# A change to a kernel

A Trainium2 kernel in raw Bass. Each change is traced through the code before it is run; then its result is given, and at the end why.

## The inputs

From the reference program:

~~~python
D_MODEL = 1024
BATCH = 1
SEQ = 512
DEPTH = 2
DEC_BATCH = 8
DEC_SEQ = 1
PAST_LEN = 4096
PAGE_SIZE = 128
A_HEADS = 8
A_NOPE = 64
A_ROPE = 32
A_V = 64
A_Q_LORA = 384
A_KV_LORA = 256
ROPE_BASE = 10000.0
ATT_BLOCK = 128
SM_SCALE = (A_NOPE + A_ROPE) ** -0.5
B_HEADS = 4
B_DK = 128
B_DV = 128
B_CHUNK = 16
C_WIDTH = D_MODEL
C_KERNEL = 3
D_FF = ((8 * D_MODEL // 3 + 127) // 128) * 128
RMS_EPS = 1e-6
N_AB_LAYERS = (DEPTH + 1) // 2
N_C_LAYERS = DEPTH // 2
AB_SPLITS = (A_Q_LORA, A_KV_LORA, A_ROPE, B_HEADS * B_DK, B_HEADS * B_DK, B_HEADS * B_DV, B_HEADS * B_DV)
AB_IN = A_Q_LORA + A_KV_LORA + A_ROPE + 2 * B_HEADS * B_DK + 2 * B_HEADS * B_DV
AB_MIX = A_HEADS * A_V + B_HEADS * B_DV
kernel_name = 'hybrid_mla_hgrn2_shortconv_macaron_step'
_drawn_inputs = setup_inputs
def setup_inputs(seed: int = 0) -> dict:
    key = jax.random.key(seed)
    ks = jax.random.split(key, 24)
    f32 = jnp.float32
    n_pages = PAST_LEN // PAGE_SIZE
    n_pool = (DEC_BATCH * n_pages * 5) // 4
    def w(k, shape, fan_in):
        return jax.random.normal(k, shape, f32) * (fan_in ** -0.5)
    def gain(k, shape):
        return 1.0 + 0.05 * jax.random.normal(k, shape, f32)
    page_table = jax.random.permutation(ks[6], n_pool)[:DEC_BATCH * n_pages].reshape(DEC_BATCH, n_pages).astype(jnp.int32)
    return {
        'x_prompt': jax.random.normal(ks[0], (BATCH, SEQ, D_MODEL), f32),
        'x_sample': jax.random.normal(ks[1], (DEC_BATCH, DEC_SEQ, D_MODEL), f32),
        'cache_ckv': jax.random.normal(ks[2], (N_AB_LAYERS, n_pool, PAGE_SIZE, A_KV_LORA), f32),
        'cache_kpe': jax.random.normal(ks[3], (N_AB_LAYERS, n_pool, PAGE_SIZE, A_ROPE), f32),
        'state_hgrn': 0.5 * jax.random.normal(ks[4], (N_AB_LAYERS, DEC_BATCH, B_HEADS, B_DK, B_DV), f32),
        'state_conv': jax.random.normal(ks[5], (N_C_LAYERS, DEC_BATCH, C_KERNEL - 1, C_WIDTH), f32),
        'page_table': page_table,
        'norm_g': gain(ks[7], (DEPTH, 3, D_MODEL)),
        'final_norm_g': gain(ks[8], (D_MODEL,)),
        'w_ffn_gate': w(ks[9], (DEPTH, 2, D_MODEL, D_FF), D_MODEL),
        'w_ffn_up': w(ks[10], (DEPTH, 2, D_MODEL, D_FF), D_MODEL),
        'w_ffn_down': w(ks[11], (DEPTH, 2, D_FF, D_MODEL), D_FF),
        'w_in_ab': w(ks[12], (N_AB_LAYERS, D_MODEL, AB_IN), D_MODEL),
        'g_q_lora': gain(ks[13], (N_AB_LAYERS, A_Q_LORA)),
        'g_kv_lora': gain(ks[14], (N_AB_LAYERS, A_KV_LORA)),
        'w_uq': w(ks[15], (N_AB_LAYERS, A_Q_LORA, A_HEADS * (A_NOPE + A_ROPE)), A_Q_LORA),
        'w_ukv': w(ks[16], (N_AB_LAYERS, A_KV_LORA, A_HEADS * (A_NOPE + A_V)), A_KV_LORA),
        'hgrn_lower_bound': 0.1 * jax.random.normal(ks[17], (DEPTH + 1, B_HEADS * B_DK), f32),
        'g_hgrn_out': gain(ks[18], (N_AB_LAYERS, B_DV)),
        'w_out_ab': w(ks[19], (N_AB_LAYERS, AB_MIX, D_MODEL), AB_MIX),
        'w_in_c': w(ks[20], (N_C_LAYERS, D_MODEL, 3 * C_WIDTH), D_MODEL),
        'w_conv_c': w(ks[21], (N_C_LAYERS, C_KERNEL, C_WIDTH), C_KERNEL),
        'w_out_c': w(ks[22], (N_C_LAYERS, C_WIDTH, D_MODEL), C_WIDTH),
    }
def setup_inputs(seed=0):
    import zlib
    import numpy as np
    out = dict(_drawn_inputs(seed))
    spreads = {}
    factors = {'cache_ckv': 2.826, 'cache_kpe': 5.191, 'g_q_lora': 8.0}
    for name, (base, spread) in spreads.items():
        noise = np.random.default_rng([zlib.crc32(name.encode()), seed]).standard_normal(out[name].shape)
        drawn = base * np.exp(spread * noise) if base else spread * noise
        out[name] = jnp.asarray(drawn.astype(out[name].dtype))
    for name, factor in factors.items():
        out[name] = (out[name] * factor).astype(out[name].dtype)
    return out
~~~

## The kernel

This version passes the check below. Parts that the changes do not touch are left out, as marked.

~~~python
from contextlib import ExitStack
import numpy as np
import concourse.bass as bass
from concourse import mybir
from concourse.alu_op_type import AluOpType as ALU
F32 = mybir.dt.float32
F32R = mybir.dt.float32r
I32 = mybir.dt.int32
ACT = mybir.ActivationFunctionType
AX = mybir.AxisListType
P = 128
D_MODEL, SEQ, BATCH_D, D_FF = 1024, 512, 8, 2816
NT = SEQ + BATCH_D
# ... lines 14 to 16 left out
HEADS, NOPE, ROPE, VDIM, Q_LORA, KV_LORA = 8, 64, 32, 64, 384, 256
QC, CC = Q_LORA // P, KV_LORA // P
BH, DK = 4, 128
CHUNK = 16
PAGE, PAGES, POOL = 128, 32, 320
SM_SCALE = (NOPE + ROPE) ** -0.5
EPS = 1e-6
NEG = -1e30
UNIT = 8 * P
# ... lines 26 to 30 left out
C_CQ, C_CKV, C_KPE, C_F, C_Q, C_I, C_G = 0, 3, 5, 6, 10, 14, 18
UQ_UNITS, UKV_UNITS = 3, 2
# ... lines 33 to 37 left out
U0, G0 = {}, {}
_u = _g = 0
for _name, _units, _groups in PHASES:
    U0[_name], G0[_name] = _u, _g
    _u, _g = _u + _units, _g + _groups
N_UNITS = _u
BLOCKS = SEQ // P
CH_BLK = P // CHUNK
ROWG = 2
RG = P // ROWG
CH_ROW = CH_BLK // ROWG
HG = BH * BLOCKS
JOB = 2
SK = 3
SR = (KV_LORA + ROPE) // SK
S_W = SK * P
RING = 8
COLG = 4
CG = P // COLG
JOBS_SEQ = PAGES // JOB
# ... lines 58 to 60 left out
LAG = JOBS_SEQ + 4
# ... lines 62 to 67 left out
C_IDENT, C_ONES, C_ROPE, C_CAUSAL, C_INTRA, C_CHUNK, C_EPS, C_SEL, C_EVEN, C_ODD, C_DIAG, C_W = 0, 128, 256, 776, 904, 1032, 1036, 1037, 1165, 1166, 1167, 1175
G_NORM, G_FINAL, G_Q, G_KV, G_LB, G_OUT, G_CONV, G_W = 0, 48, 56, 59, 61, 73, 74, 98
def build(nc, dram):
    ctx = ExitStack()
    with ctx:
        sems = {}
        def S(name):
            if name not in sems:
                sems[name] = ctx.enter_context(nc.semaphore(name))
            return sems[name]
# ... lines 78 to 86 left out
        raw = [tile(f"raw{i}", [P, 8, P]) for i in range(3)]
# ... lines 88 to 91 left out
        at_r = top[0]
        r = tile("r", [P, NT])
        cst = tile("cst", [P, C_W])
        gain = tile("gain", [P, G_W])
# ... lines 96 to 99 left out
        k_pe = tile("k_pe", [P, NT])
# ... lines 101 to 109 left out
        def tiles_at(start, *specs):
            out = []
            for name, shape, *dt in specs:
                out.append(tile(name, shape, dt[0] if dt else F32, offset=start))
                start += (int(np.prod(shape[1:])) * 4 + 31) // 32 * 32
            assert start <= nc.sbuf_usable_end, (name, start, nc.sbuf_usable_end)
            return out
# ... lines 117 to 128 stand in the diff
        qe = z_q[:, :, 0:SEQ]
        z_f, lgf = tiles_at(R(36), ("z_f", [P, BH, NT]), ("lgf", [P, BH, SEQ]))
        squares, = tiles_at(R(40), ("squares", [P, 4, NT]))
        z_mla, = tiles_at(R(44), ("z_mla", [P, QC + CC + 1, NT]))
        ckv = z_mla[:, QC:QC + CC, :]
# ... lines 134 to 136 left out
        prob_c, = tiles_at(at_r, ("prob_c", [P, 4, P]))
        def z_col(u):
            if u < C_F:
# ... lines 140 to 158 stand in the diff
        mx_p, sum_p, mx_h, mx_m, row_t, weight, shift, row_sum, inv0, inv1, mx_row, f_s, k_s, o_ss, o_fac = tiles_at(
            at_e + COLG * JOB * S_W * 4, ("mx_p", [P, 2, BLOCKS]), ("sum_p", [P, 2, 2, BLOCKS]),
            *[(n, [P, 2]) for n in ("mx_h", "mx_m", "row_t", "weight")], *[(n, [P, 1]) for n in ("shift", "row_sum", "inv0", "inv1")], ("mx_row", [P, CG]),
# ... lines 162 to 167 left out
        ckv_s, o_sb, mx_rep, p_own0, p_own1, own_s = tiles_at(
# ... lines 169 to 175 left out
        bank = [ctx.enter_context(nc.psum_tensor(f"bank{i}", [P, 512], F32)) for i in range(8)]
        ident = cst[:, C_IDENT:C_IDENT + P]
# ... lines 178 to 182 left out
        def split_hi(n0, step=None):
# ... lines 184 to 189 left out
        def split_lo(n0, step=None):
# ... lines 191 to 193 left out
            nc.vector.tensor_tensor(w_lo[slot][:], raw[slot][:], w_hi[slot][:], ALU.subtract).then_inc(S("w_lo_done"), 1)
# ... lines 195 to 201 left out
        def multiply_half(slot, g, hf, hi, lo, k0, chunks, first, last, wait_chunk=None):
# ... lines 203 to 212 left out
        def multiply(slot, g, hi, lo, k0, chunks, first, last, wait_chunk=None):
# ... lines 214 to 216 left out
            nc.tensor.wait_ge(S("w_lo_done"), n + 1)
        def group_free(g):
            nc.tensor.wait_ge(S("drained"), 2 * g - 4)
# ... lines 220 to 277 left out
                    nc.vector.tensor_copy(t1[:, half[hf]], pair_at(g, hf)).then_inc(S("drained"), 1)
# ... lines 279 to 299 left out
        def o_block(h, b):
            return slice(b * P, (b + 1) * P)
        def tri(b):
            return b * (b + 1) // 2
        score_at = [bank[0][:, 0:P], bank[0][:, P:3 * P], bank[1][:, 0:3 * P], bank[2][:, 0:4 * P]]
# ... lines 305 to 316 stand in the diff
            return min(SLOTS, 96 + (t + 1) * (SLOTS - 96) // PROMPT_SLOTS_IN)
        def prompt_at(t):
# ... lines 319 to 332 left out
        Q_S_STEPS = SK + 2
        GATES = 6
# ... lines 335 to 353 left out
        def page_numbers(eng, k, jobs):
            _, values = nc.values_load_multi_w_load_instructions(
# ... lines 356 to 359 left out
        def _(sp):
            def stream(n_first, n_end):
                with sp.Fori(0, (n_end - n_first) // 3) as i:
                    for k in range(3):
# ... lines 364 to 369 stand in the diff
                sp.dma_start(x[:, c:c + 2, :], dram["x"][:, c:c + 2, :]).then_inc(S(f"x_loaded{c}"), 16)
            for n in range(1, 3):
# ... lines 372 to 374 left out
            n_mid = U0["uq"] // 3 * 3
            n_cache = -(-(U0["ab_out"] + 3) // 3) * 3
            stream(3, n_mid)
            sp.wait_ge(S("pages_ready"), 1)
# ... lines 379 to 385 stand in the diff
                    if k % 4 == 0:
# ... lines 387 to 395 stand in the diff
                    sp.wait_ge(S("y_ready"), KC * hf + d + 2)
                    sp.dma_start(dram["y"][:, d:d + 2, half[hf]], x[:, d:d + 2, half[hf]]).then_inc(S("y_stored"), 16)
            sp.wait_ge(S("y_stored"), 16 * KC)
        @block.gpsimd
        def _(pool):
# ... lines 401 to 408 left out
            def state_in(b):
                pool.dma_start(st[b][:], dram["state"][b]).then_inc(S(f"st_loaded{b // HALF_B}"), 16)
            quads = [0]
            def pages_to(end):
                while quads[0] < S_JOBS // COLG and COLG * quads[0] + LAG - 5 < end:
                    numbers = page_numbers(pool, COLG * quads[0], 3)
                    for j in range(3):
                        load_job(pool, "v", COLG * quads[0] + j, numbers[j])
                    quads[0] += 1
            pool.wait_ge(S("gates_ready"), GATES)
            for i in range(3):
# ... lines 420 to 450 stand in the diff
            pool.wait_ge(S("conv_kept"), 2 * KC)
            pool.dma_start(dram["conv_p"], c_tail[:]).then_inc(S("conv_stored"), 16)
# ... lines 453 to 458 left out
        def _(act):
            def prefetch(n, step=None):
                if n + 3 < N_UNITS:
                    split_hi(n + 3, step)
# ... lines 463 to 553 left out
            def queries():
                n0, g0 = U0["uq"], G0["uq"]
                for h in range(HEADS):
                    for hf in range(2):
# ... lines 558 to 562 left out
                        act.activation(q_t[0:NOPE, h, half[hf]], pair(g0 + h, hf)[0:NOPE, :], ACT.Copy).then_inc(S("q_nope"), 1)
                        act.wait_ge(S("drained"), 2 * g0 + n + 1)
# ... lines 565 to 572 stand in the diff
                    if k < S_JOBS and k % JOBS_SEQ == 9:
                        keep_scores(k // JOBS_SEQ, 0)
                    if JOBS_SEQ <= k < S_JOBS + JOBS_SEQ:
                        softmax(k // JOBS_SEQ - 1, k % JOBS_SEQ + 1)
                at_slot[0] = max(at_slot[0], end)
# ... lines 578 to 605 left out
            def hgrn():
# ... lines 607 to 611 left out
                def squared(m):
                    h, b = divmod(m, BLOCKS)
# ... lines 614 to 621 stand in the diff
                        keep(m + 2)
                    sample_to(after_hgrn(m, 0))
# ... lines 624 to 656 stand in the diff
                act.wait_ge(S("st_stored"), 16 * BATCH_D)
                for j in range(HEADS // 2):
# ... lines 659 to 668 left out
            def prompts():
                def prompt(i, t):
                    if 5 <= t < 9:
# ... lines 672 to 675 left out
                        act.activation(query_block(i, b).rearrange("p a k -> p (a k)"), score_at[b], ACT.Exp,
                                       bias=mx_p[:, 1, b:b + 1], scale=SM_SCALE, accum_out=sum_p[:, i % 2, 0, b:b + 1]) \
# ... lines 678 to 748 left out
        def _(dve):
            def prefetch(n, step=None):
                if n + 3 < N_UNITS:
                    split_lo(n + 3, step)
# ... lines 753 to 820 left out
            def ab_in():
# ... lines 822 to 829 left out
                def gates(u):
# ... lines 831 to 849 left out
                        dve.tensor_copy(f_s[:], z_f[:, :, SEQ:NT]).then_inc(S("f_kept"), 1)
                        dve.tensor_scalar(k_s[:], z_f[:, :, SEQ:NT], -1.0, 1.0, ALU.mult, ALU.add).then_inc(S("f_kept"), 1)
# ... lines 852 to 857 left out
                        dve.tensor_tensor(t1[pe_rows, :], z_mla[pe_rows, C_KPE, :], cst[pe_rows, C_ROPE:C_ROPE + NT], ALU.mult).then_inc(S("k_pe_step"), 1)
                        dve.tensor_tensor(t2[pe_rows, :], z_mla[sw_rows, C_KPE, :], cst[sw_rows, C_ROPE:C_ROPE + NT], ALU.mult).then_inc(S("k_pe_step"), 1)
                        dve.wait_ge(S("k_pe_step"), 2)
                        dve.tensor_tensor(k_pe[pe_rows, :], t1[pe_rows, :], t2[pe_rows, :], ALU.add).then_inc(S("k_pe_step"), 1)
# ... lines 862 to 875 left out
                        dve.tensor_scalar(z_f[:, :, 0:SEQ], z_f[:, :, 0:SEQ], -1.0, 1.0, ALU.mult, ALU.add).then_inc(S("gates_ready"), 1)
                        dve.wait_ge(S("exp_cum"), 1)
                        dve.tensor_copy(decay[:], lgf[:].rearrange(by_chunk, t=CHUNK)[:, :, :, CHUNK - 1]).then_inc(S("gates_ready"), 1)
                    if u in (17, 18):
# ... lines 880 to 882 left out
                        dve.tensor_tensor(t[:], z_f[:, :, 0:SEQ], t[:], ALU.mult).then_inc(S("gates_ready"), 1)
                    if u == 19:
# ... lines 885 to 890 stand in the diff
                    prefetch(n0 + u)
                    gates(u)
            def queries():
                n0, g0 = U0["uq"], G0["uq"]
                pe_rows = slice(NOPE, NOPE + ROPE)
                def rotated(n):
                    dve.wait_ge(S("q_moved"), n + 1)
                    h, cols = n // 2, half[n % 2]
                    dve.tensor_tensor(q_t[pe_rows, h, cols], t1[pe_rows, cols], t2[pe_rows, cols], ALU.add).then_inc(S("q_ready"), 1)
                for h in range(HEADS):
                    for hf in range(2):
# ... lines 902 to 906 left out
                        if n >= 2:
                            dve.wait_ge(S("q_ready"), n - 1)
                        dve.tensor_tensor(t1[NOPE:P, half[hf]], pair(g0 + h, hf)[NOPE:P, :],
# ... lines 910 to 932 stand in the diff
                dve.wait_ge(S("q_lat_mm"), 1)
                for c in range(SK):
                    rows = slice(0, min(SR, KV_LORA - c * SR))
                    dve.tensor_copy(q_s[rows, :, c, 0:HEADS].rearrange("p b h -> p h b"),
                                    X_BANK[rows, c * HB:(c + 1) * HB].rearrange("p (h b) -> p h b", h=HEADS)).then_inc(S("q_s_ready"), 1)
# ... lines 938 to 989 left out
            def sample_to(end):
                for k in range(at_slot[0], end):
                    if k == 5:
                        dve.wait_ge(S("own_mm"), 1)
                        dve.tensor_copy(own_s[0:HEADS, :], X_BANK[0:HEADS, 0:BATCH_D]).then_inc(S("own_kept"), 1)
                        dve.tensor_copy(self_row[0:BATCH_D, :], X_BANK[0:BATCH_D, 256:256 + CC * P]).then_inc(S("own_kept"), 1)
                    if k < S_JOBS and k % JOBS_SEQ == 8:
                        half_max(k // JOBS_SEQ, 0)
                    if JOBS_SEQ <= k < S_JOBS + JOBS_SEQ:
                        softmax(k // JOBS_SEQ - 1, k % JOBS_SEQ + 1)
                    if k >= LAG + JOBS_SEQ:
                        result((k - LAG) // JOBS_SEQ - 1, (k - LAG) % JOBS_SEQ + JOBS_SEQ)
                at_slot[0] = max(at_slot[0], end)
            def hgrn():
                chunk_mask = cst[:, C_CHUNK:C_CHUNK + CH_ROW]
                intra = cst[:, C_INTRA:C_INTRA + P].bitcast(I32)
                def masked(m):
# ... lines 1007 to 1011 left out
                    if m >= 3:
                        dve.wait_ge(S("o_mm"), m - 2)
# ... lines 1014 to 1022 stand in the diff
                    dve.scalar_tensor_tensor(kd[:, h, o_block(h, b)], O_BANK[:, 0:P], cst[:, C_EVEN:C_EVEN + 1], z_q[:, h, o_block(h, b)],
                                             op0=ALU.mult, op1=ALU.add).then_inc(S("o_kept"), 1)
                for m in range(HG):
                    h, b = divmod(m, BLOCKS)
                    dve.wait_ge(S("state_mm"), m + 1)
                    for c in range(CH_BLK):
# ... lines 1029 to 1038 left out
                            dve.tensor_copy(to, kv).then_inc(S("state_step"), 1)
                        else:
                            dve.wait_ge(S("state_step"), e)
                            dve.scalar_tensor_tensor(to, s_ring[:, e % (2 * CH_BLK), :], decay[:, h, CH_BLK * b + c:CH_BLK * b + c + 1],
                                                     kv, op0=ALU.mult, op1=ALU.add).then_inc(S("state_step"), 1)
# ... lines 1044 to 1100 stand in the diff
                dve.wait_ge(S("mix_lo_done"), BH)
                for t in range(BLOCKS):
                    if t < BLOCKS - 1:
# ... lines 1104 to 1165 left out
                            dve.tensor_tensor(to[:, half[hf]], pair(g + u, hf), r[:, half[hf]], ALU.mult).then_inc(S("drained"), 1)
# ... lines 1167 to 1244 left out
        def _(pe):
# ... lines 1246 to 1444 left out
            def sample_to(end):
                for k in range(at_slot[0], end):
                    if k == 4:
                        own_scores()
                    if k < S_JOBS and k % COLG == COLG - 1:
                        scores(k // COLG)
                    if LAG <= k < LAG + S_JOBS and (k - LAG) % COLG == COLG - 1:
                        values((k - LAG) // COLG)
                    if JOBS_SEQ <= k < S_JOBS + JOBS_SEQ:
                        softmax(k // JOBS_SEQ - 1, k % JOBS_SEQ + 1)
                    if k >= LAG + JOBS_SEQ:
                        result((k - LAG) // JOBS_SEQ - 1, (k - LAG) % JOBS_SEQ + JOBS_SEQ)
                at_slot[0] = max(at_slot[0], end)
            def hgrn():
                def block_scores(m):
                    h, b = divmod(m, BLOCKS)
                    if m >= 2:
                        pe.wait_ge(S("kv_kept"), m - 1)
                        pe.wait_ge(S("att_masked"), m - 1)
                    nc.tensor.transpose(bank[m % 2][:, 0:P], kd[:, h, o_block(h, b)], ident)
                    nc.tensor.transpose(bank[m % 2][:, P:2 * P], z_i[:, h, o_block(h, b)], ident)
                    mm(bank[m % 2][:, 2 * P:3 * P], ke[:, h, o_block(h, b)], qe[:, h, o_block(h, b)], start=True, stop=True) \
                        .then_inc(S("att_mm"), 1)
                def outer(m):
                    pe.wait_ge(S("v_blocks"), m + 1)
                    if m:
                        pe.wait_ge(S("state_step"), CH_BLK * m)
                    for k in range(ROWG):
                        rows = slice(k * RG, (k + 1) * RG)
                        last = mm(bank[2 + k][:], kdv[m % 3][rows, 0, :], v_blk[m % 2][rows, :, :], start=True, stop=True)
                    last.then_inc(S("state_mm"), 1)
                pe.wait_ge(S("gates_ready"), GATES)
                pe.wait_ge(S("drained"), 2 * (G0["uq"] + HEADS))
# ... lines 1478 to 1517 stand in the diff
                            last = mm(bank[3][CG * h:CG * (h + 1), 0:P], q_bd[:, h, b * CG:(b + 1) * CG], st[b][:, h, :],
                                      start=b == 0, stop=b == BATCH_D - 1)
                    if late:
                        last.then_inc(S("os_mm"), 1)
                for n, units_of in enumerate(STATE_SETS):
# ... lines 1523 to 1531 left out
                        outputs(0)
                    for u in range(len(units_of)):
# ... lines 1534 to 1550 stand in the diff
                pe.wait_ge(S("ckv_lo_done"), 1)
                pe.wait_ge(S("o_step"), BH + 1)
# ... lines 1553 to 1660 left out
    c_q, c_kv, k_pe, q_b, f_b, i_b, g_b = np.split(w_in, cuts, axis=1)
    uq = i["w_uq"][0].reshape(Q_LORA, HEADS, NOPE + ROPE)
    uq = np.concatenate([uq, np.roll(uq[:, :, NOPE:], ROPE // 2, axis=2)], axis=2)
    uq = uq.reshape(QC, P, HEADS, P).transpose(2, 0, 1, 3).reshape(UQ_UNITS, 8, P, P).transpose(0, 2, 1, 3).reshape(UQ_UNITS, P, UNIT)
# ... lines 1665 to 1668 left out
    stream = (ffn_units(i, 0, 0) + [units(t) for t in (c_q, c_kv, rope_columns(k_pe), f_b, q_b, i_b, g_b)] + [uq, ukv]
              + [units(i["w_out_ab"][0])] + ffn_units(i, 0, 1) + ffn_units(i, 1, 0) + [c_in, units(i["w_out_c"][0])]
              + ffn_units(i, 1, 1))
    w = np.concatenate(stream)
    assert w.shape[0] == N_UNITS
    gain = np.zeros((P, G_W), np.float32)
# ... lines 1675 to 1681 left out
    cst = np.zeros((P, C_W), np.float32)
# ... lines 1683 to 1712 left out
OUTS = {"y": (P, KC, NT), "ckv": (P, CC, NT), "k_pe": (ROPE, NT), "state_p": (P, BH, P), "state_s": (BATCH_D, P, BH, P),
# ... lines 1714 to 1720 left out
    dram = {k[3:]: nc.dram_tensor(k, a.shape, mybir.dt.from_np(a.dtype), kind="ExternalInput").ap() for k, a in arrays.items()}
    for k, shape in OUTS.items():
        dram[k] = nc.dram_tensor(f"out_{k}", shape, F32, kind="ExternalOutput").ap()
    build(nc, dram)
    got = run_bass_kernel_spmd(nc, [arrays], core_ids=[0]).results[0]
    y, ckv, k_pe, state_p, state_s, conv_p, conv_s = (got[f"out_{k}"] for k in OUTS)
    y = y.transpose(2, 1, 0).reshape(NT, D_MODEL)
    ckv = ckv.transpose(2, 1, 0).reshape(NT, KV_LORA)
    k_pe = k_pe.T
# ... lines 1730 to 1734 left out
~~~

## The check

Each version is built for the chip and then run in the instruction-level simulator with its race detector on. The run must end, and the outputs must be finite and agree with the reference within bounds. A version can fail by a data race, a semaphore race, a deadlock, NaN or inf, wrong values, a read of memory that it has not written, or a refusal by the build. The simulator fills memory that was never written with NaN and refuses most reads of bytes that still belong to an earlier tile. The race detector takes semaphore waits and drains, with what follows from them, as order. Queue order serves between TensorE's matmuls and transposes, except in the row-tile case below; on another engine it does not order a compute instruction's write after an earlier compute instruction's read, whatever the distance. It also counts as data races, when nothing orders them, two engines on one PSUM bank and 32-partition quadrant, reads included; two matmuls from different row tiles of one tiling mode into one bank and quadrant; and two Pool instructions in which different Q7 cores both read or both write the same 16 partitions, the cores being counted from each operand's start partition. A wait on an engine's compute instruction covers its earlier compute instructions. Most reads of SBUF or PSUM bytes last written under another tensor's name are refused, padding included.

## Change 1, to the kernel above

~~~diff
--- before.py
+++ after.py
@@ -117,12 +117,11 @@
         def R(n):
             return at_h + n * TOK
         q_t, = tiles_at(R(0), ("q_t", [P, HEADS, NT]))
+        st = tiles_at(R(8), *[(f"st{b}", [P, BH, P]) for b in range(BATCH_D)])
         v_raw = tiles_at(R(8), *[(f"v_raw{i}", [P, JOB, KV_LORA]) for i in range(RING)])
-        w_uk, = tiles_at(R(8) + 4 * JOB * KV_LORA * 4, ("w_uk", [NOPE, HEADS, KV_LORA]))
         assert RING * JOB * KV_LORA * 4 <= 8 * TOK
         z_i, kd = tiles_at(R(16), ("z_i", [P, BH, NT]), ("kd", [P, BH, SEQ]))
         z_g, ke = tiles_at(R(24), ("z_g", [P, BH, NT]), ("ke", [P, BH, SEQ]))
-        st4, st5, st6, st7 = tiles_at(R(28), *[(f"st{i}", [P, BH, P]) for i in range(4, BATCH_D)])
         m_hi, m_lo = tiles_at(R(16), ("m_hi", [P, KC, NT], F32R), ("m_lo", [P, KC, NT], F32R))
         z_q, = tiles_at(R(32), ("z_q", [P, BH, NT]))
         v_t, = tiles_at(R(32), ("v_t", [P, BLOCKS, HEADS * VDIM]))
@@ -140,19 +139,18 @@
                 return z_mla[:, u, :]
             return (z_f, z_q, z_i, z_g)[(u - C_F) // BH][:, (u - C_F) % BH, :]
         work = R(36)
-        kdv0, kdv1, kdv2, att0, att1, att2, v_blk0, v_blk1, s_ring, s_fin, st0, st1, self_row, q_s, own_k, o_lat, decay, p_own_c = tiles_at(
+        kdv0, kdv1, kdv2, att0, att1, att2, v_blk0, v_blk1, s_ring, s_fin, kv_pad, os_sb, os_sq, self_row, q_s, own_k, o_lat, decay, p_own_c = tiles_at(
             work, *[(f"kdv{i}", [P, 2, P]) for i in range(3)], *[(f"att{i}", [P, P]) for i in range(3)],
             *[(f"v_blk{i}", [P, CH_ROW, P]) for i in range(2)], ("s_ring", [P, 2 * CH_BLK, P]), ("s_fin", [P, BH, P]),
-            *[(f"st{i}", [P, BH, P]) for i in range(2)], ("self_row", [P, CC * P]), ("q_s", [P, BATCH_D, SK, CG]),
+            ("kv_pad", [P, 2, BH, CG]), ("os_sb", [P, P]), ("os_sq", [P, P]), ("self_row", [P, CC * P]), ("q_s", [P, BATCH_D, SK, CG]),
             ("own_k", [P, SK, BATCH_D]), ("o_lat", [P, CC, HEADS, BATCH_D]), ("decay", [P, BH, SEQ // CHUNK]),
             ("p_own_c", [P, BATCH_D, BATCH_D]))
         kdv, att, v_blk = [kdv0, kdv1, kdv2], [att0, att1, att2], [v_blk0, v_blk1]
         at_blk = work + 3 * 2 * P * 4 + 3 * P * 4
-        st2, st3, v_bd, q_bd = tiles_at(at_blk, ("st2", [P, BH, P]), ("st3", [P, BH, P]), ("v_bd", [P, BATCH_D, P]),
-                                        ("q_bd", [P, BH, BATCH_D * CG]))
-        assert 2 * BH * P == 2 * CH_ROW * P and BATCH_D * P + BH * BATCH_D * CG == 2 * CH_BLK * P
-        st = [st0, st1, st2, st3, st4, st5, st6, st7]
-        kv_pad, ks_t, os_sb = tiles_at(work, ("kv_pad", [P, 2, BH, CG]), ("ks_t", [P, P]), ("os_sb", [P, P]))
+        v_bd, q_bd = tiles_at(at_blk + 2 * BH * P * 4, ("v_bd", [P, BATCH_D, P]), ("q_bd", [P, BH, BATCH_D * CG]))
+        w_uk, = tiles_at(at_blk + 2 * BH * P * 4, ("w_uk", [NOPE, HEADS, KV_LORA]))
+        assert BH * P == CH_ROW * P and BATCH_D * P + BH * BATCH_D * CG == 2 * CH_BLK * P == HEADS * KV_LORA
+        ks_t, vs_t = tiles_at(at_r, ("ks_t", [P, P]), ("vs_t", [P, P]))
         k_t, prob = tiles_at(work, ("k_t", [P, HEADS, SEQ]), ("prob", [P, 10, P]))
         assert (HEADS * SEQ + 10 * P) * 4 <= 23040 and work + 23040 + 5632 <= R(50)
         s_raw = tiles_at(at_e, *[(f"s_raw{i}", [P, JOB, S_W]) for i in range(COLG)])
@@ -305,12 +303,14 @@
         S_BANK, V_BANK, X_BANK, O_BANK = bank[4], bank[5], bank[6], bank[7]
         STATE_SETS = (((0, 0), (1, 0), (2, 0)), ((3, 0), (0, 1), (1, 1)), ((2, 1), (3, 1)))
         HALF_B = BATCH_D // 2
+        def after_state(u):
+            return u + 2
         def after_hgrn(m, part):
-            return 4 * m + part + 1
-        def after_state(u):
-            return 65 + u + 1
+            return 9 + 4 * m + part + 1
         def after_norm(n):
             return 73 + n + 1
+        def after_sample_mix(n):
+            return 81 + n + 1
         def after_kv(s):
             return 84 + s
         def after_prompt(t):
@@ -364,6 +364,9 @@
                         sp.wait_ge(S("w_lo_done"), 3 * i + (n_first + k - 2))
                         sp.dma_start(raw[k][:].rearrange("p c m -> p (c m)"), dram["w"][3 * i + (n_first + k)]) \
                             .then_inc(S(f"w_loaded{k}"), 16)
+            def load(n):
+                sp.wait_ge(S("w_lo_done"), n - 2)
+                sp.dma_start(raw[n % 3][:].rearrange("p c m -> p (c m)"), dram["w"][n]).then_inc(S(f"w_loaded{n % 3}"), 16)
             sp.dma_start(gain[:], dram["gain"]).then_inc(S("gain_loaded"), 16)
             sp.dma_start(raw[0][:].rearrange("p c m -> p (c m)"), dram["w"][0]).then_inc(S("w_loaded0"), 16)
             for c in range(0, KC, 2):
@@ -379,7 +382,9 @@
             numbers = page_numbers(sp, 0, COLG)
             for k in range(COLG):
                 load_job(sp, "s", k, numbers[k])
-            stream(n_mid, n_cache)
+            stream(n_mid, n_cache - 3)
+            load(n_cache - 3)
+            load(n_cache - 2)
             sp.wait_ge(S("half_done"), 2 * U0["ukv"])
             for k in range(COLG, S_JOBS + LAG):
                 if k < S_JOBS:
@@ -387,9 +392,10 @@
                         numbers = page_numbers(sp, k, 4)
                     load_job(sp, "s", k, numbers[k % 4])
                 if k >= LAG and (k - LAG) % 4 == 3:
-                    if k - LAG == RING - 1:
-                        sp.wait_ge(S("q_lat_mm"), 1)
+                    if k - LAG == COLG - 1:
+                        sp.wait_ge(S("st_stored"), 16 * BATCH_D)
                     load_job(sp, "v", k - LAG, page_numbers(sp, k - LAG, 1)[0])
+            load(n_cache - 1)
             stream(n_cache, N_UNITS)
             for hf in range(2):
                 for d in range(0, KC, 2):
@@ -420,31 +426,22 @@
                 pool.memset(att[i][:], 0.0).then_inc(S("att_zeroed"), 1)
             pool.wait_ge(S("half_done"), 2 * U0["uq"])
             pool.dma_start(w_uk[:], dram["w_uk"]).then_inc(S("w_uk_loaded"), 16)
-            pages_to(LAG - 4)
-            pool.wait_ge(S("ckv_stored"), 16)
-            pool.wait_ge(S("q_s_ready"), Q_S_STEPS)
-            state_in(0)
-            state_in(1)
+            for b in range(BATCH_D):
+                state_in(b)
             pool.wait_ge(S("q_lat_mm"), 1)
+            pool.memset(q_bd[:], 0.0).then_inc(S("q_cleared"), 1)
+            pool.wait_ge(S("s_step"), BH * HALF_B)
+            for b in range(HALF_B):
+                pool.dma_start(dram["state_s"][b], st[b][:]).then_inc(S("st_stored"), 16)
+            pool.wait_ge(S("s_step"), BH * BATCH_D)
+            pool.wait_ge(S("os_mm"), 1)
+            for b in range(HALF_B, BATCH_D):
+                pool.dma_start(dram["state_s"][b], st[b][:]).then_inc(S("st_stored"), 16)
+            pool.wait_ge(S("st_stored"), 16 * BATCH_D)
             for m in range(HG):
                 pages_to(after_hgrn(m, 3))
             pool.wait_ge(S("final_kept"), BH)
-            pool.wait_ge(S("o_mm"), HG)
-            state_in(2)
-            state_in(3)
-            pool.memset(q_bd[:], 0.0).then_inc(S("q_cleared"), 1)
-            pool.wait_ge(S("o_squared"), HG)
-            for b in range(HALF_B, BATCH_D):
-                state_in(b)
             pool.dma_start(dram["state_p"], s_fin[:]).then_inc(S("s_fin_stored"), 16)
-            pages_to(after_state(3))
-            pool.wait_ge(S("s_step"), BH * HALF_B)
-            for b in range(HALF_B):
-                pool.dma_start(dram["state_s"][b], st[b][:]).then_inc(S("st_stored"), 16)
-            pages_to(after_state(7))
-            pool.wait_ge(S("s_step"), BH * BATCH_D)
-            for b in range(HALF_B, BATCH_D):
-                pool.dma_start(dram["state_s"][b], st[b][:]).then_inc(S("st_stored"), 16)
             pages_to(SLOTS)
             pool.wait_ge(S("s_done"), BATCH_D * QUADS)
             pool.dma_start(w_uv[:], dram["w_uv"]).then_inc(S("w_uv_loaded"), 16)
@@ -565,8 +562,8 @@
                         if n >= 2:
                             act.wait_ge(S("q_ready"), n - 1)
                         act.activation(t2[NOPE:NOPE + ROPE, half[hf]], t1[NOPE + ROPE:P, half[hf]], ACT.Copy).then_inc(S("q_moved"), 1)
-                    if h in (2, 5, 7):
-                        prefetch(n0 + (2, 5, 7).index(h))
+                    if h in (2, 5):
+                        prefetch(n0 + (2, 5).index(h))
             at_slot = [0]
             def sample_to(end):
                 for k in range(at_slot[0], end):
@@ -614,8 +611,24 @@
                     act.wait_ge(S("o_kept"), m + 1)
                     act.activation(ke[:, h, o_block(h, b)], kd[:, h, o_block(h, b)], ACT.Square, accum_out=o_ss[:, m:m + 1]) \
                         .then_inc(S("o_squared"), 1)
+                act.wait_ge(S("kv_turned"), 1)
+                act.activation(ks_t[:], O_BANK[:, 0:P], ACT.Copy).then_inc(S("ks_kept"), 1)
+                act.wait_ge(S("q_cleared"), 1)
+                act.activation(q_bd[:, :, 0:BATCH_D * CG:CG + 1], z_q[:, :, SEQ:NT], ACT.Copy).then_inc(S("q_spread"), 1)
+                for u in range(-1, BATCH_D):
+                    sample_to(after_state(u))
+                act.wait_ge(S("os_mm"), 1)
+                act.activation(os_sb[:], bank[3][:, 0:P], ACT.Copy).then_inc(S("os_kept"), 1)
                 keep(0)
                 keep(1)
+                act.wait_ge(S("os_kept"), 1)
+                act.activation(os_sq[:], os_sb[:], ACT.Square, accum_out=o_ss[:, HG:HG + 1]).then_inc(S("os_squared"), 1)
+                def norm_factors(cols, n):
+                    act.activation(o_fac[:, cols], o_ss[:, cols], ACT.Ln, bias=cst[:, C_EPS:C_EPS + 1], scale=1.0 / DK).then_inc(S("o_log"), 1)
+                    act.wait_ge(S("o_log"), n)
+                    act.activation(o_fac[:, cols], o_fac[:, cols], ACT.Exp, scale=-0.5).then_inc(S("o_factor"), 1)
+                act.wait_ge(S("os_squared"), 1)
+                norm_factors(slice(HG, HG + 1), 1)
                 for m in range(HG):
                     h, b = divmod(m, BLOCKS)
                     if m + 2 < HG:
@@ -624,33 +637,23 @@
                     if m:
                         squared(m - 1)
                     sample_to(after_hgrn(m, 1))
+                    if m == 3:
+                        prefetch(U0["uq"] + UQ_UNITS - 1)
                     act.wait_ge(S("o_mm"), m + 1)
                     act.activation(z_q[:, h, o_block(h, b)], O_BANK[:, P:2 * P], ACT.Copy, scale=cst[:, C_ODD:C_ODD + 1]) \
                         .then_inc(S("o_odd_kept"), 1)
                     sample_to(after_hgrn(m, 3))
                 squared(HG - 1)
-                act.wait_ge(S("q_cleared"), 1)
-                act.activation(q_bd[:, :, 0:BATCH_D * CG:CG + 1], z_q[:, :, SEQ:NT], ACT.Copy).then_inc(S("q_spread"), 1)
-                act.wait_ge(S("kv_turned"), 1)
-                act.activation(ks_t[:], bank[0][:, 0:P], ACT.Copy).then_inc(S("ks_kept"), 1)
-                for u in range(-1, BATCH_D):
-                    sample_to(after_state(u))
-                act.wait_ge(S("os_mm"), 1)
-                act.activation(os_sb[:], bank[3][:, 0:P], ACT.Copy).then_inc(S("os_kept"), 1)
-                act.wait_ge(S("os_kept"), 1)
-                act.activation(ks_t[:], os_sb[:], ACT.Square, accum_out=o_ss[:, HG:HG + 1]).then_inc(S("o_squared"), 1)
-                act.wait_ge(S("o_squared"), HG + 1)
-                act.activation(o_fac[:], o_ss[:], ACT.Ln, bias=cst[:, C_EPS:C_EPS + 1], scale=1.0 / DK).then_inc(S("o_log"), 1)
-                act.wait_ge(S("o_log"), 1)
-                act.activation(o_fac[:], o_fac[:], ACT.Exp, scale=-0.5).then_inc(S("o_factor"), 1)
-                sample_to(after_norm(1))
+                act.wait_ge(S("o_squared"), HG)
+                norm_factors(slice(0, HG), 2)
                 for h in range(BH):
-                    sample_to(after_norm(2 + h))
+                    sample_to(after_norm(h))
                 act.wait_ge(S("o_turned_back"), BH + 1)
                 for h in range(BH):
                     act.wait_ge(S("o_step"), h + 2)
                     act.activation(m_hi[:, BH + h, :], z_q[:, h, :], ACT.Copy).then_inc(S("mix_hi_done"), 1)
-                    sample_to(after_norm(6 + h))
+                    sample_to(after_norm(BH + h))
+                sample_to(after_sample_mix(1))
             def keys():
                 act.wait_ge(S("k_pe_step"), 3)
                 act.wait_ge(S("s_fin_stored"), 16)
@@ -885,6 +888,33 @@
                         dve.wait_ge(S("silus"), 1)
                         dve.tensor_scalar(z_q[:, :, SEQ:NT], z_q[:, :, SEQ:NT], DK ** -0.5, None, ALU.mult).then_inc(S("gates_ready"), 1)
                         dve.scalar_tensor_tensor(qe, qe, DK ** -0.5, lgf[:], op0=ALU.mult, op1=ALU.mult).then_inc(S("gates_ready"), 1)
+                    if u == 20:
+                        own_rows()
+                    if u == 21:
+                        state_rows()
+                def own_rows():
+                    own = slice(SEQ, NT)
+                    dve.wait_ge(S("ckv_stored"), 16)
+                    dve.wait_ge(S("ckv_ready"), CC)
+                    dve.wait_ge(S("k_pe_step"), 3)
+                    dve.wait_ge(S("gates_ready"), GATES)
+                    dve.tensor_copy(ckv_s[:], ckv[:, :, own]).then_inc(S("q_s_ready"), 1)
+                    for chunk, row, c, at in ((0, 0, 0, 0), (0, 32, 0, 32), (0, 64, 0, 64), (0, 96, 1, 0), (1, 0, 1, 32),
+                                              (1, 32, 1, 64), (1, 64, 2, 0), (1, 96, 2, 32)):
+                        dve.tensor_copy(own_k[at:at + 32, c, :], ckv[row:row + 32, chunk, own]).then_inc(S("own_k_ready"), 1)
+                    dve.tensor_copy(own_k[NOPE:NOPE + ROPE, SK - 1, :], k_pe[NOPE:NOPE + ROPE, own]).then_inc(S("own_k_ready"), 1)
+                    dve.wait_ge(S("q_s_ready"), 1)
+                    dve.wait_ge(S("own_k_ready"), 9)
+                    dve.memset(q_s[:], 0.0).then_inc(S("att_cleared"), 1)
+                    dve.memset(own_s[:], NEG).then_inc(S("att_cleared"), 1)
+                    dve.memset(p_own_c[:], 0.0).then_inc(S("att_cleared"), 1)
+                def state_rows():
+                    dve.wait_ge(S("f_kept"), 2)
+                    dve.wait_ge(S("drained"), 2 * (g0 + C_I + BH))
+                    dve.memset(kv_pad[:], 0.0).then_inc(S("pad_step"), 1)
+                    dve.wait_ge(S("pad_step"), 1)
+                    dve.tensor_copy(kv_pad[:, 0, :, 0:BATCH_D], k_s[:]).then_inc(S("pad_step"), 1)
+                    dve.tensor_copy(kv_pad[:, 1, :, 0:BATCH_D], z_i[:, :, SEQ:NT]).then_inc(S("pad_step"), 1)
                 factor_ready(READS["ab"])
                 for u in range(AB_UNITS):
                     drain(u)
@@ -910,23 +940,12 @@
                                           cst[NOPE:P, C_ROPE + hf * HALF:C_ROPE + (hf + 1) * HALF], ALU.mult).then_inc(S("drained"), 1)
                         if n:
                             rotated(n - 1)
-                    if h in (2, 5, 7):
-                        prefetch(n0 + (2, 5, 7).index(h))
+                    if h in (2, 5):
+                        prefetch(n0 + (2, 5).index(h))
                 rotated(2 * HEADS - 1)
             at_slot = [0]
             def sample_queries():
-                dve.wait_ge(S("ckv_stored"), 16)
-                dve.tensor_copy(ckv_s[:], ckv[:, :, SEQ:NT]).then_inc(S("q_s_ready"), 1)
-                own = slice(SEQ, NT)
-                for chunk, row, c, at in ((0, 0, 0, 0), (0, 32, 0, 32), (0, 64, 0, 64), (0, 96, 1, 0), (1, 0, 1, 32),
-                                          (1, 32, 1, 64), (1, 64, 2, 0), (1, 96, 2, 32)):
-                    dve.tensor_copy(own_k[at:at + 32, c, :], ckv[row:row + 32, chunk, own]).then_inc(S("own_k_ready"), 1)
-                dve.tensor_copy(own_k[NOPE:NOPE + ROPE, SK - 1, :], k_pe[NOPE:NOPE + ROPE, own]).then_inc(S("own_k_ready"), 1)
-                dve.wait_ge(S("q_s_ready"), 1)
-                dve.wait_ge(S("own_k_ready"), 9)
-                dve.memset(q_s[:], 0.0).then_inc(S("att_cleared"), 1)
-                dve.memset(own_s[:], NEG).then_inc(S("att_cleared"), 1)
-                dve.memset(p_own_c[:], 0.0).then_inc(S("att_cleared"), 1)
+                dve.wait_ge(S("q_ready"), 2 * HEADS)
                 dve.wait_ge(S("att_cleared"), 3)
                 dve.tensor_copy(q_s[NOPE:NOPE + ROPE, :, SK - 1, 0:HEADS].rearrange("p b h -> p h b"), q_t[NOPE:NOPE + ROPE, :, SEQ:NT]) \
                     .then_inc(S("q_s_ready"), 1)
@@ -1014,9 +1033,35 @@
                     else:
                         dve.wait_ge(S("att_zeroed"), 3)
                     dve.copy_predicated(att[m % 3][:], intra, bank[m % 2][:, 2 * P:3 * P]).then_inc(S("att_masked"), 1)
+                dve.wait_ge(S("kv_turned"), 1)
+                dve.tensor_copy(vs_t[:], V_BANK[:, 0:P]).then_inc(S("vs_kept"), 1)
+                sample_queries()
+                dve.wait_ge(S("q_lat_mm"), 1)
+                dve.wait_ge(S("vs_kept"), 1)
+                dve.tensor_tensor(v_bd[:], vs_t[:].unsqueeze(1).to_broadcast([P, BATCH_D, P]),
+                                  cst[:, C_DIAG:C_DIAG + BATCH_D].unsqueeze(2).to_broadcast([P, BATCH_D, P]), ALU.mult).then_inc(S("v_spread"), 1)
+                sample_to(after_state(-1))
+                unit = 0
+                for n, units_of in enumerate(STATE_SETS):
+                    dve.wait_ge(S("kv_mm"), n + 1)
+                    for i, (h, late) in enumerate(units_of):
+                        if h == 0:
+                            dve.wait_ge(S(f"st_loaded{late}"), 16 * HALF_B)
+                        for b in range(late * HALF_B, (late + 1) * HALF_B):
+                            at = (b - late * HALF_B) * P
+                            last = dve.scalar_tensor_tensor(st[b][:, h, :], st[b][:, h, :], f_s[:, h, b:b + 1], bank[i][:, at:at + P],
+                                                            op0=ALU.mult, op1=ALU.add)
+                            last.then_inc(S("s_step"), 1)
+                        sample_to(after_state(unit))
+                        unit += 1
                 masked(0)
                 masked(1)
-                sample_queries()
+                dve.wait_ge(S("o_factor"), 1)
+                dve.tensor_scalar(os_sb[:], os_sb[:], o_fac[:, HG:HG + 1], None, ALU.mult).then_inc(S("o_scaled"), 1)
+                dve.wait_ge(S("o_turned_back"), 1)
+                dve.wait_ge(S("q_spread"), 1)
+                dve.scalar_tensor_tensor(z_q[:, :, SEQ:NT], O_BANK[:, 0:P].rearrange("p (h b) -> p h b", h=BH)[:, :, 0:BATCH_D],
+                                         gain[:, G_OUT:G_OUT + 1], z_g[:, :, SEQ:NT], op0=ALU.mult, op1=ALU.mult).then_inc(S("o_step"), 1)
                 def evacuated(m):
                     h, b = divmod(m, BLOCKS)
                     dve.wait_ge(S("o_odd_kept"), m + 1)
@@ -1044,57 +1089,31 @@
                     sample_to(after_hgrn(m, 1))
                     if m + 2 < HG:
                         masked(m + 2)
+                    if m == 3:
+                        prefetch(U0["uq"] + UQ_UNITS - 1)
                     sample_to(after_hgrn(m, 2))
                     if b == BLOCKS - 1:
                         dve.wait_ge(S("state_step"), CH_BLK * (m + 1))
                         dve.tensor_copy(s_fin[:, h, :], s_ring[:, (CH_BLK * (m + 1)) % (2 * CH_BLK), :]).then_inc(S("final_kept"), 1)
                     sample_to(after_hgrn(m, 3))
                 evacuated(HG - 1)
-                dve.wait_ge(S("o_mm"), HG)
-                dve.memset(kv_pad[:], 0.0).then_inc(S("pad_step"), 1)
-                dve.wait_ge(S("pad_step"), 1)
-                dve.tensor_copy(kv_pad[:, 0, :, 0:BATCH_D], k_s[:]).then_inc(S("pad_step"), 1)
-                dve.tensor_copy(kv_pad[:, 1, :, 0:BATCH_D], z_i[:, :, SEQ:NT]).then_inc(S("pad_step"), 1)
-                dve.wait_ge(S("kv_turned"), 1)
-                dve.wait_ge(S("final_kept"), BH)
-                dve.tensor_tensor(v_bd[:], bank[1][:, 0:P].unsqueeze(1).to_broadcast([P, BATCH_D, P]),
-                                  cst[:, C_DIAG:C_DIAG + BATCH_D].unsqueeze(2).to_broadcast([P, BATCH_D, P]), ALU.mult).then_inc(S("v_spread"), 1)
-                sample_to(after_state(-1))
-                unit = 0
-                for n, units_of in enumerate(STATE_SETS):
-                    dve.wait_ge(S("kv_mm"), n + 1)
-                    for i, (h, late) in enumerate(units_of):
-                        if h == 0:
-                            dve.wait_ge(S(f"st_loaded{late}"), 16 * HALF_B)
-                        for b in range(late * HALF_B, (late + 1) * HALF_B):
-                            at = (b - late * HALF_B) * P
-                            last = dve.scalar_tensor_tensor(st[b][:, h, :], st[b][:, h, :], f_s[:, h, b:b + 1], bank[i][:, at:at + P],
-                                                            op0=ALU.mult, op1=ALU.add)
-                            last.then_inc(S("s_step"), 1)
-                        sample_to(after_state(unit))
-                        unit += 1
-                dve.wait_ge(S("o_factor"), 1)
-                dve.tensor_scalar(os_sb[:], os_sb[:], o_fac[:, HG:HG + 1], None, ALU.mult).then_inc(S("o_scaled"), 1)
+                dve.wait_ge(S("o_factor"), 2)
+                dve.wait_ge(S("o_kept"), HG)
                 for h in range(BH):
                     o_h = kd[:, h, :].rearrange("p (b v) -> p b v", b=BLOCKS)
                     dve.tensor_tensor(o_h, o_h, o_fac[:, BLOCKS * h:BLOCKS * (h + 1)].unsqueeze(2).to_broadcast([P, BLOCKS, P]), ALU.mult) \
                         .then_inc(S("o_scaled"), 1)
-                sample_to(after_norm(1))
-                dve.wait_ge(S("silus"), 2)
-                dve.wait_ge(S("o_turned_back"), 1)
-                dve.scalar_tensor_tensor(z_q[:, :, SEQ:NT], O_BANK[:, 0:P].rearrange("p (h b) -> p h b", h=BH)[:, :, 0:BATCH_D],
-                                         gain[:, G_OUT:G_OUT + 1], z_g[:, :, SEQ:NT], op0=ALU.mult, op1=ALU.mult).then_inc(S("o_step"), 1)
+                    sample_to(after_norm(h))
                 for h in range(BH):
                     dve.wait_ge(S("o_turned_back"), h + 2)
                     dve.scalar_tensor_tensor(z_q[:, h, 0:SEQ], bank[h][:], gain[:, G_OUT:G_OUT + 1], z_g[:, h, 0:SEQ],
                                              op0=ALU.mult, op1=ALU.mult).then_inc(S("o_step"), 1)
-                    sample_to(after_norm(2 + h))
-                dve.wait_ge(S("st_stored"), 16 * BATCH_D)
+                    sample_to(after_norm(BH + h))
                 dve.wait_ge(S("o_step"), BH + 1)
+                dve.wait_ge(S("mix_hi_done"), BH)
                 for h in range(BH):
-                    dve.wait_ge(S("mix_hi_done"), h + 1)
                     dve.tensor_tensor(m_lo[:, BH + h, :], z_q[:, h, :], m_hi[:, BH + h, :], ALU.subtract).then_inc(S("mix_lo_done"), 1)
-                    sample_to(after_norm(6 + h))
+                sample_to(after_sample_mix(1))
             def keys():
                 for h in range(HEADS):
                     sample_to(after_kv(h))
@@ -1478,40 +1497,13 @@
                 pe.wait_ge(S("q_nope"), 2 * HEADS)
                 latent_queries(HEADS - 2)
                 latent_queries(HEADS - 1)
-                block_scores(0)
-                block_scores(1)
-                outer(0)
-                for m in range(HG):
-                    h, b = divmod(m, BLOCKS)
-                    if m + 2 < HG:
-                        block_scores(m + 2)
-                    sample_to(after_hgrn(m, 0))
-                    if m + 1 < HG:
-                        outer(m + 1)
-                    else:
-                        pe.wait_ge(S("state_step"), CH_BLK * HG)
-                    sample_to(after_hgrn(m, 1))
-                    if m:
-                        pe.wait_ge(S("o_kept"), m)
-                    mm(O_BANK[:, 0:2 * P], att[m % 3][:], kdv[m % 3][:, 1:2, :].to_broadcast([P, 2, P]), start=True, stop=False)
-                    for odd in range(2):
-                        for j in range(COLG):
-                            c = 2 * j + odd
-                            if b or c:
-                                cols = slice(b * P + j * CG, b * P + (j + 1) * CG)
-                                last = mm(O_BANK[CG * j:CG * (j + 1), odd * P:(odd + 1) * P], qe[:, h, cols],
-                                          s_ring[:, (CH_BLK * m + c) % (2 * CH_BLK), :], start=False, stop=odd == 1)
-                    last.then_inc(S("o_mm"), 1)
-                    sample_to(after_hgrn(m, 3))
                 pe.wait_ge(S("pad_step"), 3)
-                pe.wait_ge(S("kv_kept"), HG)
-                pe.wait_ge(S("att_masked"), HG)
                 for i in range(2):
-                    last = nc.tensor.transpose(bank[i][:, 0:P], kv_pad[:, i].rearrange("p h b -> p (h b)"), ident)
+                    last = nc.tensor.transpose((O_BANK, V_BANK)[i][:, 0:P], kv_pad[:, i].rearrange("p h b -> p (h b)"), ident)
                 last.then_inc(S("kv_turned"), 1)
                 sample_to(after_state(-1))
+                pe.wait_ge(S("v_spread"), 1)
                 pe.wait_ge(S("ks_kept"), 1)
-                pe.wait_ge(S("v_spread"), 1)
                 def outputs(late):
                     for b in range(late * HALF_B, (late + 1) * HALF_B):
                         for h in range(BH):
@@ -1534,17 +1526,47 @@
                         sample_to(after_state(3 * n + u))
                 pe.wait_ge(S("s_step"), BH * BATCH_D)
                 outputs(1)
-                for h in range(-1, BH):
+                block_scores(0)
+                block_scores(1)
+                pe.wait_ge(S("os_kept"), 1)
+                outer(0)
+                pe.wait_ge(S("o_scaled"), 1)
+                nc.tensor.transpose(O_BANK[:, 0:P], os_sb[:], ident).then_inc(S("o_turned_back"), 1)
+                for m in range(HG):
+                    h, b = divmod(m, BLOCKS)
+                    if m + 2 < HG:
+                        block_scores(m + 2)
+                    sample_to(after_hgrn(m, 0))
+                    if m + 1 < HG:
+                        outer(m + 1)
+                    else:
+                        pe.wait_ge(S("state_step"), CH_BLK * HG)
+                    sample_to(after_hgrn(m, 1))
+                    if m:
+                        pe.wait_ge(S("o_kept"), m)
+                    else:
+                        pe.wait_ge(S("o_step"), 1)
+                    mm(O_BANK[:, 0:2 * P], att[m % 3][:], kdv[m % 3][:, 1:2, :].to_broadcast([P, 2, P]), start=True, stop=False)
+                    for odd in range(2):
+                        for j in range(COLG):
+                            c = 2 * j + odd
+                            if b or c:
+                                cols = slice(b * P + j * CG, b * P + (j + 1) * CG)
+                                last = mm(O_BANK[CG * j:CG * (j + 1), odd * P:(odd + 1) * P], qe[:, h, cols],
+                                          s_ring[:, (CH_BLK * m + c) % (2 * CH_BLK), :], start=False, stop=odd == 1)
+                    last.then_inc(S("o_mm"), 1)
+                    sample_to(after_hgrn(m, 3))
+                pe.wait_ge(S("kv_kept"), HG)
+                pe.wait_ge(S("att_masked"), HG)
+                for h in range(BH):
                     pe.wait_ge(S("o_scaled"), h + 2)
-                    if h < 0:
-                        last = nc.tensor.transpose(O_BANK[:, 0:P], os_sb[:], ident)
-                    else:
-                        for b in range(BLOCKS):
-                            last = nc.tensor.transpose(bank[h][:, b * P:(b + 1) * P], kd[:, h, o_block(h, b)], ident)
+                    for b in range(BLOCKS):
+                        last = nc.tensor.transpose(bank[h][:, b * P:(b + 1) * P], kd[:, h, o_block(h, b)], ident)
                     last.then_inc(S("o_turned_back"), 1)
-                    sample_to(after_norm(1 if h < 0 else 2 + h))
+                    sample_to(after_norm(h))
                 for h in range(BH):
-                    sample_to(after_norm(6 + h))
+                    sample_to(after_norm(BH + h))
+                sample_to(after_sample_mix(1))
             def keys():
                 n0 = U0["ukv"]
                 unit_ready(n0 + UKV_UNITS - 1)
~~~

### Trace

**Step 1. The hunks in order.**
- Tiles: `st0`..`st7` all move to `R(8)` over `v_raw`. `w_uk` and `v_bd`/`q_bd` lie over `s_ring`. `ks_t`, `vs_t` go to `at_r`. `kv_pad`, `os_sb`, `os_sq` replace `st0`, `st1` inside `work`.
- Slots: the state phase takes slots 0..8, `after_hgrn` starts at 9, and `after_sample_mix` is new.
- SP: `load` helper; the last weight unit before `n_cache` moves behind the page jobs; the first SP `v` job waits on `st_stored`.
- Pool: all states are loaded early, stored, then pages.
- ACT: `prefetch` moves from h = 7 to m = 3; state outputs and their norm come before the HGRN loop; `os_squared` is new.
- DVE: `own_rows` and `state_rows` move into `ab_in`; the state update precedes the loop.
- PE: `kv_pad` transposes go to `O_BANK`/`V_BANK`; state products precede the loop.

**Step 2. `st` over `v_raw`.** Eight states are 8*4*128*4 = 16384 bytes; `v_raw` is 8*2*256*4 = 16384; 8*TOK is 16640. Does a page overwrite a live state? Pool issues the second four stores only after `s_step` 32 and `os_mm` 1, so PE's last read of `st` is finished. It then waits for `st_stored` 128 before `pages_to`. SP waits for 128 too, at k = 23, its first `v` job. Eight stores of 16 are exactly 128. Both waits cover stores and PE reads.

**Step 3. `w_uk`, `v_bd`, `q_bd`.** `at_blk` is work+4608 and the new base is work+8704, which is `s_ring`'s start. `w_uk` is 8*256*4 = 8192 bytes, `v_bd` 4096 and `q_bd` 4096. Pool clears `q_bd` after `q_lat_mm`, and DVE writes `v_bd` after `q_lat_mm`. The first write of `s_ring` follows `state_mm` 1, which PE raises in `outer(0)`, after `outputs(1)`. Ordered.

**Step 4. PSUM in the state phase.** The `kv_pad` transposes follow `drained` and `q_nope` for all heads. `ks_kept` and `v_spread` (behind `vs_kept`) release `O_BANK` and `V_BANK`. `block_scores(0)` writes bank 0 after `s_step` 32, the last DVE read. `outer(0)` writes banks 2 and 3 after `os_kept`. The `os_sb` transpose into `O_BANK` waits for `o_scaled` 1, and the m = 0 product waits for `o_step` 1. Every bank handover has a wait.

**Step 5. Can the new order deadlock?** PE raises `os_mm`, then issues both block scores, then waits for `os_kept`. ACT copies `os_sb`, runs `keep(0)` and `keep(1)`, then squares and raises `o_factor` 1. DVE runs `masked(0)`, `masked(1)`, then waits for `o_factor` 1 and raises `o_scaled` 1. PE then transposes, and DVE raises `o_step` 1. No cycle in the printed lines. `norm_factors` counts `o_log` 1 then 2 and `o_factor` 1 then 2; DVE waits for 1 and 2.

**Step 6. Weight loading.** `load(n)` waits for `w_lo_done` n-2, the same slot rule as `stream`. The split of unit `U0["ab_out"]` is what moved to m = 3. If `n_cache - 1` is `ab_out+3`, its wait needs that split, and putting it behind the pages avoids blocking them. `PHASES` is left out, so the residue of `ab_out` mod 3 cannot be confirmed; the remaining prefetches are hidden too. Nothing printed shows a block.

**Step 7. Early writes over `z_mla`.** `z_mla` begins at work+16640: `c_q` runs to 22880, `ckv` to 27040. `own_rows` now clears `q_s` over the end of `c_q` and part of `ckv`. It waits for `ckv_stored`, `q_s_ready` 1 and `own_k_ready` 9 first, so its own reads of the sample columns precede the clear. `decay` lands at 25696..26208, inside prompt columns of `ckv` chunk 1 (from 24960); the sample columns at 27008 are untouched. Whether the split of `c_q` and the store of `ckv` precede these writes is in left-out lines.

**Step 8. The packing of `work` in bytes.**
- `kdv` 0..3072, `att` ..4608, `v_blk` ..8704, `s_ring` ..16896, `s_fin` ..18944.
- Before: `st0`, `st1` ..23040, so `self_row` started at 23040. That is the number in `assert (HEADS * SEQ + 10 * P) * 4 <= 23040`.
- After: `kv_pad` is 2*4*32*4 = 1024 (..19968), `os_sb` 512 (..20480), `os_sq` 512 (..20992). `self_row` is now 20992..22016, and `q_s` starts at 22016.

Does the later overlay still stop below `self_row`? `k_t` is 8*512*4 = 16384 bytes from `work`; `prob` is 10*128*4 = 5120, ending at 21504. The slice `prob[:, 9, :]` occupies 20992..21504, exactly the first 128 floats of `self_row`. The assert still compares 21504 with the old 23040, so it passes and the build says nothing.

**Step 9. Are both live together?** DVE writes `self_row[0:BATCH_D, :]` once, at slot 5, for all eight sequences. `prob` has `tri(4)` = 10 blocks, one per causal block pair of a head, so block 9 is (3, 3) and belongs to the full set. Prompt work starts near slot 96 (`96 + (t + 1) * ...`). The samples go on: `result` runs for k >= 36 in periods of 16, and the last sequence ends past slot 148. `self_row` holds each sequence's own value row, so sequences 5 to 7 still need it after the first prompt. Its reader is in a left-out line; the once-only write for all eight samples and the old boundary kept at its start point to that use. `q_s` and `p_own_c` lie above 21504 and survive.

**Step 10. Form of that failure.** The `self_row` write is far earlier, and the first `prob` write follows prompt scores on PE, which come after PE's previous sample reads. The next read of `self_row` then finds bytes last written as `prob`. The simulator refuses this before values are compared. Were the two accesses unordered, a race report could come instead.

**Step 11. `r` overlay.** `ks_t` and `vs_t` take 1024 of `r`'s 2080 bytes. No fault visible.

**Step 12. Weighing.** The reordering's handovers close. The shrunken `work` layout does not: `self_row` slid 2048 bytes down, under `prob` block 9, while its guard kept the constant 23040. The forecast is a refused read of `self_row` during the prompt phase. A race report or hidden early-write trouble ranks below it.

Verdict before the run: it reads memory that it has not written, or goes out of bounds (chance of passing: 13 in 100).

### Result

The version failed with a data race.

~~~text
RaceCondition: Single-core race (core 0)
WRITE(sb_decay_129) without proper synchronization with prior op READ(sb_z_mla_104) that updates ckv_stored to 16, but this WRITE only waited on ckv_stored >= 0. The prior op is SDMA packets on SWDGE queue 0 (qPoolDynamic) engines 0,1,2,3,4,5,6,7,8,9,10,11,12,13,14,15 (#3 on engine 0).
Prior Instruction I-2912 :  PL DMACopy out=[dt.float32@out_ckv_set:[[1040, 128], [1, 1040]]] in=[dt.float32@sb_z_mla_104_set+1560:[[3120, 128], [1, 1040]]] queue=qPoolDynamic mode=Copy oob_is_err=True cce_op=AluOpType.bypass single_packet=False ant_dge_precooked=False  update:S[ckv_stored]+=16
Current Instruction I-8328 : DVE TensorCopy wait:S[exp_cum]>=1 out=[dt.float32@sb_decay_129_set:[[128, 128], [1, 128]]] in=[dt.float32@sb_lgf_102_set+15:[[2048, 128], [16, 128]]]  update:S[gates_ready]++1
~~~

## Trying a fix

Steps 7 and 8 found it: `kv_pad`, `os_sb` and `os_sq` shrink `work` by 2048 bytes, putting `decay` over `ckv`, which the store waiting for `ckv_stored` 16 still reads. Restoring `self_row` to 23040 also clears `prob`; a wait before `decay` would not, and could deadlock behind `gates_ready`.

~~~diff
--- before.py
+++ after.py
@@ -140,8 +140,10 @@
             return (z_f, z_q, z_i, z_g)[(u - C_F) // BH][:, (u - C_F) % BH, :]
         work = R(36)
-        kdv0, kdv1, kdv2, att0, att1, att2, v_blk0, v_blk1, s_ring, s_fin, kv_pad, os_sb, os_sq, self_row, q_s, own_k, o_lat, decay, p_own_c = tiles_at(
+        kdv0, kdv1, kdv2, att0, att1, att2, v_blk0, v_blk1, s_ring, s_fin, kv_pad, os_sb, os_sq = tiles_at(
             work, *[(f"kdv{i}", [P, 2, P]) for i in range(3)], *[(f"att{i}", [P, P]) for i in range(3)],
             *[(f"v_blk{i}", [P, CH_ROW, P]) for i in range(2)], ("s_ring", [P, 2 * CH_BLK, P]), ("s_fin", [P, BH, P]),
-            ("kv_pad", [P, 2, BH, CG]), ("os_sb", [P, P]), ("os_sq", [P, P]), ("self_row", [P, CC * P]), ("q_s", [P, BATCH_D, SK, CG]),
+            ("kv_pad", [P, 2, BH, CG]), ("os_sb", [P, P]), ("os_sq", [P, P]))
+        self_row, q_s, own_k, o_lat, decay, p_own_c = tiles_at(
+            work + 23040, ("self_row", [P, CC * P]), ("q_s", [P, BATCH_D, SK, CG]),
             ("own_k", [P, SK, BATCH_D]), ("o_lat", [P, CC, HEADS, BATCH_D]), ("decay", [P, BH, SEQ // CHUNK]),
             ("p_own_c", [P, BATCH_D, BATCH_D]))
~~~

`decay` returns to 27744..28256, past the end of `ckv` at 27040, and `self_row` starts above the end of `prob` at 21504. The group ends at 28512, within the 28672 that the assert allows. No semaphore count changes. The remaining risk is the earlier writes: `kv_pad` and `w_uk` still overlie `c_q`, and `q_s` overlies `ckv`. The last readers of `c_q` and the store of `ckv` stand in left-out lines and likely finish before the new writes, so a pass is more likely than not. Chance of passing: 66 in 100.

The patched version passed the check.

The run confirms that the restored addresses close the race and that no other fault then shows in the check; the patched version was not run on a chip. It cures the overlap with no added wait, and leaves bytes 20992..23040 without a tile of these two groups. "the store waiting for `ckv_stored` 16" is false: the store raises that semaphore. The deadlock "behind `gates_ready`" guesses at left-out lines. The assert's 23040 is still not tied to `self_row`.

## Why change 1 failed

By the check's rule, only semaphore waits and drains, with what follows from them, order a DVE write after a DMA's read. Before the change the address alone protected `decay`: 27744 lies past the stored range. On a chip, the Trainium skill's page "DMA: Bandwidth & Descriptors" makes the full completion count the only sign that a DMA is finished, so an unread part of `ckv` could be stored as decay values.

The trace in hindsight. Step 7 computed the right bytes, "`decay` lands at 25696..26208, inside prompt columns of `ckv` chunk 1", then cleared only the sample columns and passed the store's order to left-out lines. The printed code of `gates` shows `dve.wait_ge(S("exp_cum"), 1)` directly before the copy, and the diff shows the `ckv_stored` wait in `own_rows`, reached later at `u == 20`. Comparing with the old address would have shown the overlap to be new.

Step 8 adds up correctly: `prob` ends at 21504 and `self_row` starts at 20992, while the assert still holds 23040. That second fault is likely but was not seen in a run, since the race stopped the version first. The patched version does not have it, because `self_row` is back at 23040. Ranking it first ignored that the decay copy runs in `ab_in`, long before any prompt block. Step 12 ranked a race and early-write trouble below it.

To carry over. When a change shrinks one tile in a packed overlay, recompute the address of every later tile, and for each new overlap show that the waits and drains, with what follows from them, put every earlier access to the old bytes, the reads of DMA stores included, before that tile's first write.
